# A change to a kernel

A Trainium2 kernel in raw Bass. Each change is traced through the code before it is run; then its result is given, and at the end why.

## The inputs

From the reference program:

~~~python
D_MODEL = 1024
BATCH = 1
SEQ = 2048
DEPTH = 1
DEC_BATCH = 1
DEC_SEQ = 64
PAST_LEN = 128
CHUNK = 64
MIX_WIDTH = D_MODEL
ATTN_WIDTH = MIX_WIDTH // 2
POOL_WIDTH = MIX_WIDTH - ATTN_WIDTH
HEAD_DIM = 64
N_HEADS = ATTN_WIDTH // HEAD_DIM
POOL_WINDOWS = (2, 4, 8, 16)
N_POOL_GROUPS = len(POOL_WINDOWS)
POOL_GROUP = POOL_WIDTH // N_POOL_GROUPS
POOL_HIST = max(POOL_WINDOWS) - 1
Q_BLOCK = 128
EPS = 1e-6
IN_COLS = 4 * ATTN_WIDTH + N_HEADS + 2 * POOL_WIDTH
kernel_name = "fox_pool_hybrid_stream_step"
_drawn_inputs = setup_inputs
def setup_inputs(seed: int = 0) -> dict:
    key = jax.random.key(seed)
    ks = jax.random.split(key, 20)
    f32 = jnp.float32
    D = D_MODEL
    nrm = lambda k, s: jax.random.normal(k, s, f32)
    return {
        "x_prompt": nrm(ks[0], (BATCH, SEQ, D)),
        "x_sample": nrm(ks[1], (DEC_BATCH, DEC_SEQ, D)),
        "c_prompt": nrm(ks[2], (BATCH, D)),
        "c_sample": nrm(ks[3], (DEC_BATCH, D)),
        "cache_k": nrm(ks[4], (DEPTH, DEC_BATCH, PAST_LEN, N_HEADS, HEAD_DIM)),
        "cache_v": nrm(ks[5], (DEPTH, DEC_BATCH, PAST_LEN, N_HEADS, HEAD_DIM)),
        "cache_logf": jax.nn.log_sigmoid(nrm(ks[6], (DEPTH, DEC_BATCH, PAST_LEN, N_HEADS)) + 2.0),
        "state_pool": nrm(ks[7], (DEPTH, DEC_BATCH, POOL_HIST, POOL_WIDTH)),
        "norm_g": 1.0 + 0.05 * nrm(ks[8], (DEPTH, D)),
        "w_ada": 0.3 * D ** -0.5 * nrm(ks[9], (DEPTH, D, 3 * D)),
        "b_ada": 0.02 * nrm(ks[10], (DEPTH, 3 * D)),
        "w_in": D ** -0.5 * nrm(ks[11], (DEPTH, D, IN_COLS)),
        "b_f": 0.1 * nrm(ks[12], (DEPTH, N_HEADS)),
        "w_pool": POOL_GROUP ** -0.5 * nrm(ks[13], (DEPTH, N_POOL_GROUPS, POOL_GROUP, POOL_GROUP)),
        "pool_scale": 1.0 + 0.1 * nrm(ks[14], (DEPTH, POOL_WIDTH)),
        "w_out": MIX_WIDTH ** -0.5 * nrm(ks[15], (DEPTH, MIX_WIDTH, D)),
        "final_g": 1.0 + 0.05 * nrm(ks[16], (D,)),
    }
def setup_inputs(seed=0):
    import zlib
    import numpy as np
    out = dict(_drawn_inputs(seed))
    spreads = {}
    factors = {'cache_k': 8.0, 'cache_v': 8.0, 'cache_logf': 8.0, 'state_pool': 8.0, 'pool_scale': 7.873}
    for name, (base, spread) in spreads.items():
        noise = np.random.default_rng([zlib.crc32(name.encode()), seed]).standard_normal(out[name].shape)
        drawn = base * np.exp(spread * noise) if base else spread * noise
        out[name] = __import__('jax').numpy.asarray(drawn.astype(out[name].dtype))
    for name, factor in factors.items():
        out[name] = (out[name] * factor).astype(out[name].dtype)
    return out
~~~

## The kernel

This version passes the check below. Parts that the changes do not touch are left out, as marked.

~~~python
from contextlib import ExitStack
import concourse.bass as bass
from concourse import mybir
F32 = mybir.dt.float32
F32R = mybir.dt.float32r
BF16 = mybir.dt.bfloat16
ALU = mybir.AluOpType
ACT = mybir.ActivationFunctionType
AX = mybir.AxisListType.X
P = 128
D = 1024
KT = D // P
# ... lines 13 to 18 stand in the diff
GROUPS = 4
WINDOWS = (2, 4, 8, 16)
HIST = 15
A = 512
T = SEQ + DEC
TC = T + PAST
# ... lines 25 to 31 stand in the diff
COL_U = COL_F + HEADS
COL_PG = COL_U + A
ROW_CP, ROW_CS, ROW_G, ROW_B, ROW_PS, NROWS = 0, 8, 16, 24, 48, 52
class Scope(ExitStack):
    def __init__(self, nc, tag):
        super().__init__()
        self.nc, self.tag = nc, tag
    def sb(self, name, shape, dt=F32):
        return self.enter_context(self.nc.sbuf_tensor(f"{self.tag}_{name}", shape, dt))
    def ps(self, name, shape, dt=F32):
        return self.enter_context(self.nc.psum_tensor(f"{self.tag}_{name}", shape, dt))
    def sem(self, name):
        return self.enter_context(self.nc.semaphore(f"{self.tag}_{name}"))
def raw(x):
    return x.bitcast(F32)
class Tile:
    def __init__(self, n, kind, g):
        self.n, self.kind, self.g = n, kind, g
        base = {"K": COL_K, "Q": COL_Q, "U": COL_U, "PG": COL_PG, "AG": COL_AG}[kind]
# ... lines 51 to 55 left out
        self.c0, self.n = CHUNKS[c]
class Use:
    def __init__(self, j, slots):
        self.j, self.slot, self.turn = j, j % slots, j // slots
# ... lines 60 to 63 left out
NT = NQ + 1
PARTS = [(p * 512, 512) for p in range(4)] + [(SEQ, DEC)]
NP = len(PARTS)
U_DEC = HIST + SEQ
U_ALL = U_DEC + HIST + DEC
VC = A + HEADS
ACC_RING, M_RING, F_RING, ROW_RING, HL_RING, D_RING = 5, 3, 2, 2, 2, 2
# ... lines 71 to 103 left out
M_USES = uses(lambda kind, x: kind in ("cache", "state", "f_sum", "f_turn", "k_rows", "mix", "tails"), M_RING)
# ... lines 105 to 125 left out
ROW_USES = {key: Use(j, ROW_RING) for key, j in ROW_EV.items()}
# ... lines 127 to 131 left out
def load_qk(sp, dram, bufs, h, landed, which=range(QK_PARTS)):
    pair, e = divmod(h, 2)
    lo, hi, top = e * DH, (e + 1) * DH, DH + 4
    q, k = dram["q"], dram["k"]
    qa, qb, ka, kb = bufs
# ... lines 137 to 142 left out
        dst, src = parts[n]
        sp.dma_start(raw(dst), src).then_inc(landed, 16)
def stage_project(nc, io, keep, dram):
    ODD = [1.0 / n for n in (15, 13, 11, 9, 7, 5, 3)]
    NM = NT * HEADS
    HALF = A // 2
    V_HALF = ((0, HALF + HEADS), (HALF + HEADS, VC))
    GATE_AT = 3
    with Scope(nc, "prj") as s:
# ... lines 152 to 156 left out
        st = s.sb("st", [P, 6, NT])
# ... lines 158 to 167 left out
        wphi, wplo, u, gsc, sa, sb_ = (keep[n] for n in ("wphi", "wplo", "u", "gsc", "sa", "sb"))
        dhi, dlo, of = keep["dhi"], keep["dlo"], keep["of"]
        lx, cum, fs, fhi, fr = (keep[n] for n in ("lx", "cum", "fs", "fhi", "fr"))
        with Scope(nc, "val") as a:
# ... lines 172 to 178 stand in the diff
            wraw = b.sb("wraw", [P, KT, P])
            whi, wlo = [None] * 2, [None] * 2
            for n in range(2):
                whi[n] = b.sb(f"whi{n}", [P, KT, P], F32R)
                wlo[n] = b.sb(f"wlo{n}", [P, KT, P], F32R)
            row = [b.sb(f"row{n}", [P, 512]) for n in range(ROW_RING)]
# ... lines 185 to 196 left out
        (rows_in, const, turned, cols_ok, silu_ok, m_full, m_row, m_col, ab, g_in, gb_in,
         g_full, g_ok, g_out, small_in, w_hi, w_lo, sq, var, rs, nr, xn_ok, xturn, hf_ok,
         hi_ok, lo_ok, v_full, vf_ok, vhi_ok, vlo_ok, cv_in) = (s.sem(n) for n in names)
        ada_in = [s.sem(f"ada_in{k}") for k in range(KT)]
        vw_in = [s.sem(f"vw_in{k}") for k in range(2)]
        x_in = [s.sem(f"x_in{n}") for n in range(2)]
# ... lines 203 to 212 stand in the diff
        hl_out = [s.sem(f"hl_out{n}") for n in range(HL_RING)]
        cols, ident = keep["cols"], keep["ident"]
        rows = ah[0:NROWS, KT - 1, 528:528 + P]
        slab = al[:, :, 0:2 * D]
        graw = ah[:, :, D:2 * D]
        vraw = ah[:, :, D - VC:D]
        QUAD = [slice(32 * n, 32 * n + 2) for n in range(4)]
# ... lines 220 to 222 left out
        pair = sc[:, :].rearrange("p (w k) -> p k w", w=2)
        win = io["w_in"][0].rearrange("(k p) n -> p k n", p=P)
        wada = io["w_ada"][0].rearrange("(k p) n -> p k n", p=P)
        GATE_SLOT = (GATE_AT + 2) % 2
# ... lines 227 to 305 left out
        def _(sp):
# ... lines 307 to 340 left out
            for kind, x in PROJECT_EVENTS:
# ... lines 342 to 392 left out
                elif kind == "tails":
                    use = ROW_USES["tails", x]
                    m_wait(sp, m_free, ("tails", x), 1)
                    dst = io["pool_prompt"][0, 0] if x == 0 else io["pool_sample"][0, 0]
# ... lines 397 to 399 left out
            sp.wait_ge(f_out, 16 * 22)
            for n in range(2):
                sp.wait_ge(hl_out[n], 32 * sum(1 for v in HL_USES.values() if v.slot == n))
                sp.wait_ge(row_out[n], 16 * sum(row_dmas(k) for k, v in ROW_USES.items() if v.slot == n))
# ... lines 404 to 420 stand in the diff
                    pool.memset(early[:, g, t:t + 1], w / min(t + 1, w)).then_inc(early_ok, 1)
            for t in range(NT):
                n = rows_of(t)
# ... lines 424 to 429 stand in the diff
                                   ALU.subtract).then_inc(wt_lo, 1)
        @block.tensor
        def _(pe):
            def turn(t):
# ... lines 434 to 441 left out
                for k in range(KT):
                    mm = pe.transpose(xps[b][:, k * P:k * P + n], xn[t % 2][0:n, k * P:(k + 1) * P], ident[0:n, 0:n])
                mm.then_inc(xturn, 1)
            def gate():
                pe.wait_ge(g_in, 64)
                pe.wait_ge(hf_ok, KT * (GATE_AT + 1))
                for k in range(KT):
                    for n in range(4):
                        cs = slice(n * 256, (n + 1) * 256)
                        mm = pe.matmul(xps[GATE_SLOT][QUAD[n], cs], pair[:, k, :], graw[:, k, cs],
                                       start=(k == 0), stop=(k == KT - 1))
                mm.then_inc(g_full, 1)
            def value(t):
# ... lines 455 to 459 left out
                for h, w, split in ((hhi, vhi_w, w_hi), (hhi, vlo_w, w_lo), (hlo, vhi_w, w_lo)):
                    if h is hlo:
                        pe.wait_ge(lo_ok, t + 1)
                    for k in range(KT):
                        if t == 0:
                            pe.wait_ge(split, k + 1 if h is hhi else KT)
                        for half, (a0, a1) in enumerate(V_HALF):
                            mm = pe.matmul(vps[t % 2][0:n, half, 0:a1 - a0], h[:, k, ts], w[:, k, a0:a1],
# ... lines 468 to 474 stand in the diff
                pe.wait_ge(ada_in[k], 16)
                for n in range(4):
                    mm = pe.matmul(ada[n][QUAD[n], :], pair[:, k, :], slab[:, k, n * 512:(n + 1) * 512],
# ... lines 478 to 482 left out
            for n in range(2 * KT):
                q = n // 4
                mm = pe.transpose(ada[q][:, n % 4 * 2:n % 4 * 2 + 2], mrow[q][:, n % 4 * P:(n % 4 + 1) * P], ident[QUAD[q], QUAD[q]])
# ... lines 486 to 608 left out
            def weights(n):
                act.wait_ge(wt_in, 16 * (n + 1))
                if n >= 2:
                    act.wait_ge(full, NCH * (n - 1))
                act.activation(whi[n % 2][:, :, :], wraw[:, :, :], ACT.Copy).then_inc(wt_hi, 1)
# ... lines 614 to 919 left out
        self.index, self.head, self.groups = index, head, groups
        self.rows = slice(4 * groups[0], 4 * groups[-1] + 4)
        self.pair, self.e = divmod(head, 2)
# ... lines 923 to 925 left out
        self.step, self.row, self.m, self.q0 = step, row, m, q0
        self.w0, self.k0, self.n, self.b = w0, k0, n, b
        self.mask0, self.last = mask0, last
class Piece:
    def __init__(self, step, c, row, m, part, w0, n):
        self.step, self.c, self.row, self.m, self.part, self.w0, self.n = step, c, row, m, part, w0, n
class Unit:
    def __init__(self, step, out, c, tile, w0, keys, q0, width, skip):
        self.step, self.out, self.c, self.tile, self.w0, self.keys = step, out, c, tile, w0, keys
        self.q0, self.width, self.skip, self.n = q0, width, skip, width - skip
        self.dec = tile >= NQ
        self.first = self.last = False
class Out:
    def __init__(self, step, q0, width):
        self.step, self.q0, self.width, self.cols = step, q0, width, slice(q0, q0 + width)
NR = NQ + 1
PIECE = 1024
STEP_GROUPS = ((0, 1), (2,), (3,))
NG = len(STEP_GROUPS)
STEPS = [Step(NG * h + n, h, groups) for h in range(HEADS) for n, groups in enumerate(STEP_GROUPS)]
BLOCKS, PIECES, UNITS, OUTS = [], [], [], []
# ... lines 947 to 957 left out
        for row in range(4 * c + 3, 4 * c - 1, -1):
# ... lines 959 to 976 left out
        u.first = n == 0 or st.units[n - 1].out is not u.out
        u.last = n == len(st.units) - 1 or st.units[n + 1].out is not u.out
        if u.last:
            u.out.last_unit = u
for _st in STEPS:
    plan(_st)
class Slice:
    def __init__(self, k):
# ... lines 985 to 1018 stand in the diff
            return max(at("value", x.last_unit.i), at("add", x.i - O_RING))
        if kind == "low":
            return at("high", x.i)
        if kind == "add":
# ... lines 1023 to 1037 stand in the diff
            return 275 + 83 * x.n // 100, 170
        if kind in ("w_high", "w_low"):
            return (930 if kind == "w_high" else 1130), 150
# ... lines 1041 to 1046 stand in the diff
        for _ in range(todo):
            best = None
            for (engine, kind), table in tables.items():
# ... lines 1050 to 1069 stand in the diff
    with Scope(nc, "att") as s:
        o_raw, o_lo = keep["o_raw"], keep["o_lo"]
        with Scope(nc, "ohi") as a:
            o_hi = a.sb("w", [P, KT, D], F32R)
        qk = [keep["qk"], (s.sb("qa1", [P, T], F32R), s.sb("qb1", [KQ, T], F32R),
                           s.sb("ka1", [P, TC], F32R), s.sb("kb1", [KQ, TC], F32R))]
        qa, qb, ka, kb = ([x[n] for x in qk] for n in range(4))
        with Scope(nc, "gat") as a:
            gate = a.sb("gate", [P, 2, D])
            st_ = a.sb("st", [P, 6, NT])
# ... lines 1080 to 1082 left out
        with Scope(nc, "zin") as a:
# ... lines 1084 to 1087 left out
            y = a.sb("y", [P, 2, D])
            o = a.sb("o", [P, 2, D])
            fg = a.sb("fg", [P, D])
            junk = a.sb("junk", [P, D], BF16)
# ... lines 1092 to 1102 stand in the diff
        ag = [s.sb(f"ag{n}", [P, 512]) for n in range(2)]
        zhi = [s.sb(f"zhi{n}", [P, 512], F32R) for n in range(2)]
        zlo = [s.sb(f"zlo{n}", [P, 512], F32R) for n in range(2)]
        sps = [s.ps(f"sps{n}", [P, 512]) for n in range(S_RING)]
        tps = [s.ps(f"tps{n}", [P, 512]) for n in range(T_RING)]
        ops = [s.ps(f"ops{n}", [P, 512]) for n in range(O_RING)]
# ... lines 1109 to 1125 stand in the diff
        full_h = (full0, full1)
        acc = [[sps[0], sps[1]], [tps[0], tps[1]]]
        W = [P] * NQ + [DEC]
        TOKENS = [0, 1, NQ] + list(range(2, NQ))
# ... lines 1130 to 1136 left out
        def weights(st, row, w0, n):
            at = {0: 512 * row, 1: 4 * 512 + (row % 4) * 1024, 2: (row % 4) * 1536, 3: (row % 4) * 2048, 4: 4 * 512 + 4 * 1024}[row // 4]
            at += ARENA - SIZES[st.index % NG] if st.index % 2 else 0
            return wts[0:DEC if row == NQ else P, at + w0:at + w0 + n]
        def rows_done(st):
            return sum(sum(b.last for b in x.blocks) for x in STEPS[:st.index + 1])
        def gates(out):
            return NS * out.step.pair + out.i % NS
# ... lines 1145 to 1158 left out
        def rec_out(sp, st):
            sp.wait_ge(rect_ok, st.index + 1)
            h, e, r, first = st.head, st.e, st.rows, 0 in st.groups
            at = rec_at(P * r.start)
# ... lines 1163 to 1169 stand in the diff
            for out in st.outs:
                n = gates(out)
                if n >= 2:
                    sp.wait_ge(g_lo, n - 1)
                sp.dma_start(ag[n % 2][:, 0:out.width], dram["ag"][st.pair, :, out.cols]).then_inc(rb_in[n % 2], 16)
                for e in range(2):
                    sp.dma_start(rb[n % 2][halves(e)[0], 0:out.width],
                                 dram["rden"][2 * st.pair + e, rec_at(out.q0):rec_at(out.q0) + out.width].partition_broadcast(DH)).then_inc(rb_in[n % 2], 16)
                if n >= 1:
                    gate_out(sp, n - 1)
# ... lines 1180 to 1184 left out
        def z_gate(t):
            order = [out.q0 for out in OUTS if out.step.pair == PAIRS - 1 and out.step.e == 1]
            return LAST + order.index(SEQ if t == NQ else 512 * (t // 4))
        def load_token(sp, i):
            t = TOKENS[i]
            b, n, c0, g = i % 2, W[t], t * P, z_gate(t)
# ... lines 1191 to 1200 left out
        def _(sp):
# ... lines 1202 to 1207 left out
            load_v(sp, 1)
            for st in STEPS:
                if st is STEPS[-1]:
                    sp.wait_ge(t_full, STEPS[-2].units[-1].i + 1)
# ... lines 1212 to 1217 stand in the diff
                    load_qk(sp, dram, qk[st.e], st.head + 2, qk_in[st.e])
                elif at == NG - 1 and st.head + 2 == HEADS:
                    sp.wait_ge(s_full, st.blocks[-1].i + 1)
                    for n in range(2):
                        k = slice(n * KT // 2, (n + 1) * KT // 2)
                        sp.dma_start(o_raw[:, k, :], wv[:, k, :]).then_inc(w_in, 16)
                elif at == 0 and st.head >= 1:
                    sp.wait_ge(val_ok, STEPS[st.index - 1].units[-1].i + 1)
                    if st.head < HEADS - 1:
                        load_v(sp, st.head + 1)
# ... lines 1228 to 1234 stand in the diff
            for i in range(2, len(TOKENS)):
                load_token(sp, i)
                if i == 3:
                    gate_out(sp, NS * PAIRS - 1)
            for n in range(2):
                sp.wait_ge(z_out[n], 32 * (NS * PAIRS // 2))
# ... lines 1241 to 1244 left out
        def _(pe):
            for kind, x in ORDER["PE"]:
                st = x.step
                h, e = st.head, st.e
                if kind == "score":
                    if x is BLOCKS[0]:
                        pe.wait_ge(keep["qk0_in"], QK)
                    elif h >= 1 and x is STEPS[NG * h].blocks[0]:
                        pe.wait_ge(qk_in[e], QK * (h // 2 + e))
                    if x.i >= S_RING:
                        pe.wait_ge(s_free, x.i - S_RING + 1)
# ... lines 1256 to 1271 stand in the diff
                    else:
                        for t in range(x.skip // P, 4):
                            mm = pe.transpose(bank[:, t * P:(t + 1) * P], weights(st, 4 * x.c + t, x.w0, P),
                                              keep["ident"][:, :])
                    mm.then_inc(t_full, 1)
                elif kind == "value":
                    if h == 0 and x.i in FIRST_UNITS:
                        c = FIRST_UNITS.index(x.i)
                        pe.wait_ge(v0_in[c], 16 * (3 if c == 0 else 1))
                    elif h >= 1 and x is STEPS[NG * h].units[0]:
# ... lines 1282 to 1288 stand in the diff
                        mm = pe.matmul(bank[:, x.skip:x.width], vt[e][0:x.keys, x.tile, :],
                                       part[b][0:x.keys, x.skip:x.width],
# ... lines 1291 to 1297 stand in the diff
                if i >= 2:
# ... lines 1299 to 1306 stand in the diff
                            out = acc[b][m][0:n, :]
                            pe.matmul(out, zh[b][:, k, 0:n], o_hi[:, k, cols], start=(k == 0), stop=False)
                            pe.matmul(out, zh[b][:, k, 0:n], o_lo[:, k, cols], start=False, stop=False)
                            mm = pe.matmul(out, zl[b][:, k, 0:n], o_hi[:, k, cols], start=False, stop=(k == KT - 1))
                        else:
                            pe.matmul(acc[b][m][:, :], zh[b][:, k, :], o_hi[:, k, cols], start=(k == 0), stop=False)
                            mm = pe.matmul(acc[b][m][:, :], zh[b][:, k, :], o_lo[:, k, cols], start=False, stop=(k == KT - 1))
# ... lines 1314 to 1316 left out
        def _(act):
            for kind, x in ORDER["ACT"]:
# ... lines 1319 to 1325 left out
                if kind == "exp":
                    act.wait_ge(row_ok, rows_done(st) - sum(b.last for b in st.blocks) + 1
                                + [b.row for b in st.blocks if b.last].index(x.row))
                    if x.i == st.pieces[0].i and st.index >= 2 * NG:
                        act.wait_ge(rec_ok, st.index - 2 * NG + 1)
# ... lines 1331 to 1336 stand in the diff
                        act.wait_ge(val_ok, x.i - W_RING + 1)
                    act.activation(whi[x.i % W_RING][0:x.keys, x.skip:x.width], tps[x.i % T_RING][0:x.keys, x.skip:x.width],
                                   ACT.Copy).then_inc(hi_ok, 1)
                elif kind == "out":
                    b = x.i % O_RING
                    main, low = halves(e)
# ... lines 1343 to 1379 left out
        def _(dve):
            for kind, x in ORDER["DVE"]:
                if kind == "w_low":
                    dve.wait_ge(w_hi, x.i + 1)
                    dve.tensor_tensor(o_lo[:, x.i, :], o_raw[:, x.i, :], raw(o_hi[:, x.i, :]), ALU.subtract).then_inc(w_lo, 1)
                    continue
                st = x.step if kind != "den" else x
                e = st.e
                if kind == "score":
# ... lines 1389 to 1398 stand in the diff
                elif kind == "low":
                    b = x.i % W_RING
                    dve.wait_ge(hi_ok, x.i + 1)
                    dve.tensor_tensor(wlo[b][0:x.keys, x.skip:x.width], tps[x.i % T_RING][0:x.keys, x.skip:x.width],
                                      raw(whi[b][0:x.keys, x.skip:x.width]), ALU.subtract).then_inc(lo_ok, 1)
                elif kind == "add":
# ... lines 1405 to 1407 left out
                    if st.pair >= 1:
                        dve.wait_ge(g_lo, gates(x) - NS + 1)
                    dve.tensor_tensor(att[main, x.cols], ops[b][main, 0:x.width], tmp[main, b, 0:x.width],
                                      ALU.add).then_inc(out_ok, 1)
# ... lines 1412 to 1430 stand in the diff
                which = 0 if t < NQ else 1
                r = [st_[0:n, j, i:i + 1] for j in range(6)]
                def residual(m):
                    cols = slice(m * 512, (m + 1) * 512)
# ... lines 1435 to 1439 left out
                for m in range(2):
                    cols = slice(m * 512, (m + 1) * 512)
# ... lines 1442 to 1477 left out
                if i < LAST_TILE:
                    if i >= 2:
                        dve.wait_ge(y_out[b], 16 * (i // 2))
                    dve.scalar_tensor_tensor(out=o[0:n, b, :], in0=y[0:n, b, :], scalar=r[4], in1=fg[0:n, :],
                                             op0=ALU.mult, op1=ALU.mult).then_inc(o_ok, 1)
                else:
# ... lines 1484 to 1508 stand in the diff
        ("k_prompt", (1, 1, SEQ, HEADS, DH)), ("v_prompt", (1, 1, SEQ, HEADS, DH)), ("logf_prompt", (1, 1, SEQ, HEADS)),
        ("pool_prompt", (1, 1, HIST, A)),
        ("k_sample", (1, 1, DEC, HEADS, DH)), ("v_sample", (1, 1, DEC, HEADS, DH)), ("logf_sample", (1, 1, DEC, HEADS)),
        ("pool_sample", (1, 1, HIST, A))]
_SCRATCH = {"v": [NQ + 2, P, HEADS * P], "k": [PAIRS, 2, P, TC], "q": [PAIRS, 2, P, T], "ag": [PAIRS, P, T],
            "fqp": [4, HEADS, SEQ], "fqd": [4, HEADS, DEC], "fkp": [4, HEADS, SEQ], "fkd": [4, HEADS, DEC + PAST],
            "gate": [2, D], "z": [2, KT, P, T], "rden": [HEADS, T + DEC]}
def build(nc, io):
# ... lines 1517 to 1526 stand in the diff
        with Scope(nc, "til") as b:
            keep["wphi"] = b.sb("wphi", [P, GROUPS, P], F32R)
            keep["wplo"] = b.sb("wplo", [P, GROUPS, P], F32R)
# ... lines 1530 to 1538 left out
            keep["sb"] = b.sb("sb", [P, HIST + 512])
# ... lines 1540 to 1545 left out
            keep["o_raw"] = a.sb("w", [P, KT, D])
        with Scope(nc, "olo") as a:
            keep["o_lo"] = a.sb("w", [P, KT, D], F32R)
# ... lines 1549 to 1558 left out
def kernel(**inputs):
# ... lines 1560 to 1564 left out
    for name in _IN:
        a = np.ascontiguousarray(inputs[name])
        arrays[f"in_{name}"] = a
        io[name] = nc.dram_tensor(f"in_{name}", a.shape, mybir.dt.from_np(a.dtype), kind="ExternalInput").ap()
    for name, shape in _OUT:
        io[name] = nc.dram_tensor(f"out_{name}", shape, F32, kind="ExternalOutput").ap()
# ... lines 1571 to 1573 left out
~~~

## The check

Each version is built for the chip and then run in the instruction-level simulator with its race detector on. The run must end, and the outputs must be finite and agree with the reference within bounds. A version can fail by a data race, a semaphore race, a deadlock, NaN or inf, wrong values, a read of memory that it has not written, or a refusal by the build. The simulator fills memory that was never written with NaN and refuses most reads of bytes that still belong to an earlier tile. The race detector takes semaphore waits and drains, with what follows from them, as order. Queue order serves between TensorE's matmuls and transposes, except in the row-tile case below; on another engine it does not order a compute instruction's write after an earlier compute instruction's read, whatever the distance. It also counts as data races, when nothing orders them, two engines on one PSUM bank and 32-partition quadrant, reads included; two matmuls from different row tiles of one tiling mode into one bank and quadrant; and two Pool instructions in which different Q7 cores both read or both write the same 16 partitions, the cores being counted from each operand's start partition. A wait on an engine's compute instruction covers its earlier compute instructions. Most reads of SBUF or PSUM bytes last written under another tensor's name are refused, padding included.

## Change 1, to the kernel above

~~~diff
--- before.py
+++ after.py
@@ -13,6 +13,7 @@
 SEQ = 2048
 DEC = 64
 PAST = 128
+MASK_COLS = DEC + 4 * P
 HEADS = 8
 DH = 64
 PAIRS = HEADS // 2
@@ -25,7 +26,7 @@
 NQ = SEQ // P
 EPS = 1e-6
 SCALE = 1.0 / 8.0
-MASKED = -1e30
+MASKED, LOWEST = -1e30, -3e38
 CHUNKS = [(0, 512), (512, 512), (1024, 512), (1536, 288), (1824, 288)]
 NCH = len(CHUNKS)
 COL_Q, COL_K, COL_V, COL_AG, COL_F = 0, A, 2 * A, 3 * A, 4 * A
@@ -172,7 +173,7 @@
             xt = a.sb("xt", [P, 2, D])
             xn = [keep["xn0"], a.sb("xn1", [P, D])]
             hf = a.sb("hf", [P, 2, D])
-            junk = a.sb("junk", [P, D], BF16)
+            junk = keep["junk"]
             vf = a.sb("vf", [P, 2, 512])
             vs = a.sb("vs", [P, 2, HEADS, P], F32R)
         with Scope(nc, "til") as b:
@@ -203,10 +204,10 @@
         v_out = [s.sem(f"v_out{n}") for n in range(2)]
         vs_out = [s.sem(f"vs_out{n}") for n in range(2)]
         names = ("wt_in", "wt_hi", "wt_lo", "full", "free_a", "free_d", "split_hi", "kf_ok", "m_done", "m_free", "wp_in", "wp_ok",
-                 "early_ok", "ck_in", "sp_in", "f_step", "f_exp", "f_ok", "f_hi", "f_part", "f_out",
+                 "early_ok", "masked", "ck_in", "sp_in", "f_step", "f_exp", "f_ok", "f_hi", "f_part", "f_out",
                  "d_step", "d_ok", "z_hi", "z_lo", "fill")
         (wt_in, wt_hi, wt_lo, full, free_a, free_d, split_hi, kf_ok, m_done, m_free, wp_in, wp_ok,
-         early_ok, ck_in, sp_in, f_step, f_exp, f_ok, f_hi, f_part, f_out,
+         early_ok, masked, ck_in, sp_in, f_step, f_exp, f_ok, f_hi, f_part, f_out,
          d_step, d_ok, z_hi, z_lo, fill) = (s.sem(f"t_{n}") for n in names)
         of_out = keep["of_out"]
         row_out = [s.sem(f"row_out{n}") for n in range(ROW_RING)]
@@ -404,17 +405,12 @@
         @block.gpsimd
         def _(pool):
             pool.memset(ident[:, :], 0.0).then_inc(const, 1)
-            pool.memset(keep["mask"][:, :], 0.0).then_inc(const, 1)
             pool.memset(one[:, :], 1.0).then_inc(const, 1)
-            pool.wait_ge(const, 3)
+            pool.wait_ge(const, 2)
             pool.affine_select(out=ident[:, :], in_=ident[:, :], compare_op=ALU.not_equal, fill=1.0, base=0,
                                pattern=[[-1, P]], channel_multiplier=1).then_inc(const, 1)
-            pool.affine_select(out=keep["mask"][:, :], in_=keep["mask"][:, :], compare_op=ALU.is_ge, fill=MASKED,
-                               base=0, pattern=[[-1, P]], channel_multiplier=1).then_inc(const, 1)
             pool.affine_select(out=tri[:, :], in_=one[:, :], compare_op=ALU.is_ge, fill=0.0,
                                base=0, pattern=[[1, P]], channel_multiplier=-1).then_inc(const, 1)
-            pool.wait_ge(const, 6)
-            pool.tensor_copy(keep["identb"][:, :], ident[:, :]).then_inc(const, 1)
             pool.memset(fx[:, :, :], 0.0).then_inc(fill, 1)
             for g, w in enumerate(WINDOWS):
                 for t in range(HIST + 1):
@@ -424,6 +420,12 @@
                 pool.wait_ge(hi_ok, t + 1)
                 pool.tensor_tensor(hlo[:, :, t * P:t * P + n], hf[:, t % 2, :].rearrange("p (k c) -> p k c", k=KT)[:, :, 0:n],
                                    raw(hhi[:, :, t * P:t * P + n]), ALU.subtract).then_inc(lo_ok, 1)
+            pool.wait_ge(sq, NT)
+            pool.memset(keep["mask"][:, :], 0.0).then_inc(masked, 1)
+            pool.wait_ge(masked, 1)
+            for c0, n in ((0, DEC), (DEC + 3 * P, P)):
+                pool.affine_select(out=keep["mask"][:, c0:c0 + n], in_=keep["mask"][:, c0:c0 + n], compare_op=ALU.is_ge, fill=MASKED,
+                                   base=0, pattern=[[-1, n]], channel_multiplier=1).then_inc(masked, 1)
             for t in TILES:
                 pool.wait_ge(wt_hi, t.n + 1)
                 pool.tensor_tensor(wlo[t.n % 2][:, :, :], wraw[:, :, :], raw(whi[t.n % 2][:, :, :]),
@@ -468,7 +470,7 @@
                                            start=(k == 0 and h is hhi and w is vhi_w), stop=(k == KT - 1 and h is hlo))
                 mm.then_inc(v_full, 1)
             pe.wait_ge(rows_in, 80)
-            pe.wait_ge(const, 4)
+            pe.wait_ge(const, 3)
             pe.transpose(ada[0][:, 0:NROWS], rows[:, :], ident[0:NROWS, 0:NROWS]).then_inc(turned, 1)
             pe.wait_ge(silu_ok, 1)
             for k in range(KT):
@@ -985,34 +987,59 @@
         self.i = k
 W_OUT = [Slice(k) for k in range(KT)]
 S_RING, T_RING, W_RING, O_RING = 3, 3, 6, 2
+F_UNITS = 2
+W_DVE = KT // 2
+POOL_UNITS = [u.i for u in UNITS if u.i % 4 == 3 and not u.dec and not u.skip and u.step.index < len(STEPS) - 1]
+GATED = [out for out in OUTS if out.step.e == 1]
+GATE_LAG = 6000
+def gate_step(st):
+    return st.index + (st.head < HEADS - 1)
+def dve_units(i):
+    return i + 1 - sum(j <= i for j in POOL_UNITS)
 LAST_PIECE = {u.i: max(p.i for p in u.step.pieces if p.c == u.c and (p.row == NQ) == u.dec and p.w0 <= u.w0) for u in UNITS}
 ROW_END = {(b.step.index, b.row): b.i for b in BLOCKS if b.last}
 NEVER = 1 << 40
 class Plan:
-    PRIORITY = {"PE": ("turn", "score", "value"), "ACT": ("out", "high", "exp", "w_high"), "DVE": ("low", "add", "score", "den", "w_low")}
+    PRIORITY = {"PE": ("turn", "value", "score"), "ACT": ("out", "high", "exp", "w_high"), "DVE": ("low", "add", "score", "den", "w_low"),
+                "POOL": ("p_high", "p_low", "g_lo", "g_z", "g_hi", "g_mul", "w_plow")}
     def __init__(self):
         self.end, self.next = {}, {}
-        self.free = {"PE": 0, "ACT": 0, "DVE": 0}
-        self.order = {"PE": [], "ACT": [], "DVE": []}
+        self.free = {"PE": 0, "ACT": 0, "DVE": 0, "POOL": 0}
+        self.order = {"PE": [], "ACT": [], "DVE": [], "POOL": []}
         self.short = False
-        self.tables = {"turn": UNITS, "value": UNITS, "high": UNITS, "low": UNITS, "out": OUTS, "add": OUTS, "exp": PIECES, "den": STEPS,
-                       "w_high": W_OUT, "w_low": W_OUT}
+        self.tables = {"turn": UNITS, "value": UNITS, "high": UNITS, "out": OUTS,
+                       "low": [u for u in UNITS if u.i not in POOL_UNITS], "p_high": [UNITS[i] for i in POOL_UNITS],
+                       "p_low": [UNITS[i] for i in POOL_UNITS], "g_mul": GATED, "g_hi": GATED, "g_z": GATED, "g_lo": GATED, "add": OUTS, "exp": PIECES, "den": STEPS,
+                       "w_high": W_OUT, "w_low": W_OUT[:W_DVE], "w_plow": W_OUT[W_DVE:]}
     def at(self, what, i):
         return self.end.get((what, i), NEVER) if i >= 0 else 0
+    def turned(self, i):
+        return self.at("high" if i in POOL_UNITS else "low", i)
+    def halved(self, i):
+        return self.at("p_low" if i in POOL_UNITS else "low", i)
     def arrived(self, x, c):
         return 3000 + 700 * c if x.step.head == 0 else 0
     def ready(self, engine, kind, x):
         at = self.at
         if kind == "turn":
-            return max(at("exp", LAST_PIECE[x.i]), at("low", x.i - T_RING))
+            return max(at("exp", LAST_PIECE[x.i]), self.turned(x.i - T_RING))
         if kind == "value":
-            return max(at("low", x.i), at("add", x.out.i - O_RING) if x.first else 0, self.arrived(x, x.c))
+            return max(self.halved(x.i), at("add", x.out.i - O_RING) if x.first else 0, self.arrived(x, x.c))
         if kind == "score" and engine == "PE":
             return at("copied", x.i - S_RING)
         if kind == "score":
             return max(at("score", x.i), at("turn", STEPS[x.step.index - 2].units[-1].i) if x.step.index >= 2 else 0)
         if kind == "high":
+            if x.i in POOL_UNITS:
+                r = POOL_UNITS.index(x.i)
+                return max(at("turn", x.i), at("p_low", POOL_UNITS[r - F_UNITS]) if r >= F_UNITS else 0)
             return max(at("turn", x.i), at("value", x.i - W_RING))
+        if kind == "p_high":
+            return max(at("high", x.i), at("value", x.i - W_RING))
+        if kind == "g_mul":
+            return max(at("add", x.i), at("den", gate_step(x.step)) + GATE_LAG)
+        if kind in ("p_low", "g_hi", "g_z", "g_lo"):
+            return at({"p_low": "p_high", "g_hi": "g_mul", "g_z": "g_hi", "g_lo": "g_z"}[kind], x.i)
         if kind == "exp":
             return at("copied", ROW_END[x.step.index, x.row])
         if kind == "out":
@@ -1023,15 +1050,18 @@
             return at("out", x.i)
         if kind == "w_high":
             return at("score", BLOCKS[-1].i)
-        if kind == "w_low":
+        if kind in ("w_low", "w_plow"):
             return at("w_high", x.i)
         return at("exp", x.pieces[-1].i)
     def cost(self, engine, kind, x):
         if kind == "turn":
             return 90 * (1 if x.dec else 4 - x.skip // P) + 20, 200
         if kind == "value" or (kind == "score" and engine == "PE"):
-            mask = 50 if kind == "score" and x.last else 0
-            return 24 + 6 * x.n // 7 + mask + (80 if self.short else 0), 200
+            return 24 + 9 * x.n // 10 + (80 if self.short else 0), 200
+        if kind == "w_plow":
+            return 2400, 150
+        if engine == "POOL":
+            return (650 if kind == "p_high" else 1300 if kind == "p_low" else 30 + 5 * x.width // 2), 130
         if kind in ("high", "out"):
             return 75 + 83 * (x.n if kind == "high" else x.width) // 100, 170
         if kind == "exp":
@@ -1041,6 +1071,11 @@
         if kind == "den":
             return 300, 130
         return (165 if kind == "score" and x.last else 65) + 207 * (x.width if kind == "add" else x.n) // 200, 130
+    def rank(self, engine, kind, x, t):
+        if engine != "PE" or kind != "score":
+            return self.PRIORITY[engine].index(kind)
+        waiting = sum(self.at("copied", i) > t for i in range(max(0, x.i - S_RING), x.i))
+        return -1 if waiting < 1 else 0.5 if waiting < 2 else 2
     def run(self):
         tables = {(e, k): self.tables.get(k, BLOCKS) for e, kinds in self.PRIORITY.items() for k in kinds}
         todo = sum(len(t) for t in tables.values())
@@ -1050,20 +1085,23 @@
                 n = self.next.get((engine, kind), 0)
                 if n < len(table):
                     begin = max(self.free[engine], self.ready(engine, kind, table[n]))
-                    key = (begin, self.PRIORITY[engine].index(kind))
+                    key = (begin, self.rank(engine, kind, table[n], begin))
                     if best is None or key < best[0]:
                         best = (key, engine, kind, table[n])
             (begin, _), engine, kind, x = best
             cost, latency = self.cost(engine, kind, x)
             self.free[engine] = begin + cost
             if engine == "PE":
-                self.short = kind == "turn" or (kind == "score" and x.last)
+                self.short = kind == "turn"
             name = "copied" if (engine, kind) == ("DVE", "score") else kind
             self.end[name, x.index if kind == "den" else x.i] = begin + cost + latency
             self.next[engine, kind] = self.next.get((engine, kind), 0) + 1
             self.order[engine].append((kind, x))
         return self.order
 ORDER = Plan().run()
+def mask_of(x):
+    at = 0 if x.row == NQ else DEC + 3 * P - x.mask0
+    return slice(at, at + x.n)
 def stage_finish(nc, io, keep, dram):
     KQ = DH + 4
     NB, NU, NO = len(BLOCKS), len(UNITS), len(OUTS)
@@ -1092,11 +1130,12 @@
         wts = s.sb("wts", [P, ARENA])
         whi = [s.sb(f"whi{n}", [P, 512], F32R) for n in range(W_RING)]
         wlo = [s.sb(f"wlo{n}", [P, 512], F32R) for n in range(W_RING)]
+        wf = [s.sb(f"wf{n}", [P, 512]) for n in range(F_UNITS)]
         top = s.sb("top", [P, 2, NR, 4])
         nm = s.sb("nm", [P, 2, NR])
         den = s.sb("den", [P, 2, NR, 2])
-        rec = s.sb("rec", [P, 2, NG, 32])
-        rec_t = s.sb("rec_t", [P, 2, NG, 32])
+        rec = s.sb("rec", [P, NG, 32])
+        rec_t = s.sb("rec_t", [P, NG, 32])
         tmp = s.sb("tmp", [P, 2, 512])
         att = s.sb("att", [P, T])
         rb = [s.sb(f"rb{n}", [P, 512]) for n in range(2)]
@@ -1109,17 +1148,17 @@
         qk_in = [s.sem(f"qk_in{e}") for e in range(2)]
         v_in = [s.sem(f"v_in{e}") for e in range(2)]
         names = ("s_full", "s_free", "row_ok", "exp_ok", "t_full", "hi_ok", "lo_ok", "val_ok", "low_out", "out_ok",
-                 "den_sum", "rec_zero", "rec_ok", "rect_ok", "g_mul", "g_hi", "g_z", "g_lo")
+                 "den_sum", "rec_zero", "rec_ok", "rect_ok", "p_hi", "p_ok", "g_mul", "g_hi", "g_z", "g_lo")
         (s_full, s_free, row_ok, exp_ok, t_full, hi_ok, lo_ok, val_ok, low_out, out_ok,
-         den_sum, rec_zero, rec_ok, rect_ok, g_mul, g_hi, g_z, g_lo) = (s.sem(n) for n in names)
+         den_sum, rec_zero, rec_ok, rect_ok, p_hi, p_ok, g_mul, g_hi, g_z, g_lo) = (s.sem(n) for n in names)
         rd_out, rb_in, z_out = ([s.sem(f"{n}{e}") for e in range(2)] for n in ("rd_out", "rb_in", "z_out"))
         QK, V = 16 * 10, 16 * 3
         NS, NRD = 5, 4 * NG
         v0_in = [s.sem(f"v0_in{c}") for c in range(4)]
         names = ("w_in", "w_hi", "w_lo", "p_in", "fg_in", "full0", "full1", "yg", "yr", "sq", "var", "rs", "nr", "o_ok",
-                 "d_low", "yd", "var0", "o_half", "o_half2", "y_last")
+                 "w_plo", "d_low", "yd", "var0", "o_half", "o_half2", "y_last")
         w_in, w_hi, w_lo, p_in, fg_in, full0, full1, yg, yr, sq, var, rs, nr, o_ok, \
-            d_low, yd, var0, o_half, o_half2, y_last = (s.sem(f"f_{n}") for n in names)
+            w_plo, d_low, yd, var0, o_half, o_half2, y_last = (s.sem(f"f_{n}") for n in names)
         z_in = [s.sem(f"z_in{n}") for n in range(2)]
         x_in = [s.sem(f"x_in{n}") for n in range(2)]
         y_out = [s.sem(f"y_out{n}") for n in range(2)]
@@ -1163,7 +1202,7 @@
             for b in range(4):
                 n = r.stop - r.start + (first and b < 2)
                 dst = dram["rden"][h, at:at + P * n].rearrange("(t b c) -> b t c", b=4, c=32)[b]
-                sp.dma_start(dst, rec_t[32 * b:32 * b + n, e, st.index % NG, :]).then_inc(rd_out[e], 16)
+                sp.dma_start(dst, rec_t[32 * b:32 * b + n, st.index % NG, :]).then_inc(rd_out[e], 16)
         def gate_in(sp, st):
             sp.wait_ge(rd_out[0], 16 * NRD * (st.pair + 1))
             sp.wait_ge(rd_out[1], 64 * (NG * st.pair + st.index % NG + 1))
@@ -1212,6 +1251,8 @@
                     load_token(sp, 0)
                     load_token(sp, 1)
                 rec_out(sp, st)
+                if st.index and STEPS[st.index - 1].e == 1 and gate_step(STEPS[st.index - 1]) == st.index:
+                    gate_in(sp, STEPS[st.index - 1])
                 at = st.index % NG
                 if at == NG - 1 and st.head + 2 < HEADS:
                     sp.wait_ge(s_full, st.blocks[-1].i + 1)
@@ -1228,7 +1269,7 @@
                     else:
                         for which in range(2):
                             sp.dma_start(gate[:, which, :], dram["gate"][which].partition_broadcast(P)).then_inc(p_in, 16)
-                if st.e == 1:
+                if st.e == 1 and gate_step(st) == st.index:
                     gate_in(sp, st)
             sp.wait_ge(t_full, NU)
             sp.dma_start(fg[:, :], io["final_g"].partition_broadcast(P)).then_inc(fg_in, 16)
@@ -1256,16 +1297,15 @@
                     bank = sps[x.i % S_RING]
                     q, k = slice(x.q0, x.q0 + x.m), slice(x.k0, x.k0 + x.n)
                     pe.matmul(bank[0:x.m, 0:x.n], qa[e][:, q], ka[e][:, k], start=True, stop=False)
-                    mm = pe.matmul(bank[0:x.m, 0:x.n], qb[e][:, q], kb[e][:, k], start=False, stop=not x.last)
-                    if x.last:
-                        mm = pe.matmul(bank[0:x.m, x.mask0:x.mask0 + x.m], keep["identb"][0:x.m, 0:x.m],
-                                       keep["mask"][0:x.m, 0:x.m], start=False, stop=True)
+                    mm = pe.matmul(bank[0:x.m, 0:x.n], qb[e][:, q], kb[e][:, k], start=False, stop=True)
                     mm.then_inc(s_full, 1)
                 elif kind == "turn":
                     need = max(p.i for p in st.pieces if p.c == x.c and (p.row == NQ) == x.dec and p.w0 <= x.w0)
                     pe.wait_ge(exp_ok, need + 1)
-                    if x.i >= T_RING:
-                        pe.wait_ge(lo_ok, x.i - T_RING + 1)
+                    if x.i - T_RING in POOL_UNITS:
+                        pe.wait_ge(hi_ok, x.i - T_RING + 1)
+                    elif x.i >= T_RING:
+                        pe.wait_ge(lo_ok, dve_units(x.i - T_RING))
                     bank = tps[x.i % T_RING]
                     if x.dec:
                         mm = pe.transpose(bank[0:x.keys, 0:DEC], weights(st, NQ, x.w0, x.keys), keep["ident"][0:DEC, 0:DEC])
@@ -1282,7 +1322,10 @@
                         pe.wait_ge(v_in[e], V * (h // 2 + e))
                     if x.first and x.out.i >= O_RING:
                         pe.wait_ge(out_ok, x.out.i - O_RING + 1)
-                    pe.wait_ge(lo_ok, x.i + 1)
+                    if x.i in POOL_UNITS:
+                        pe.wait_ge(p_ok, POOL_UNITS.index(x.i) + 1)
+                    else:
+                        pe.wait_ge(lo_ok, dve_units(x.i))
                     bank = ops[x.out.i % O_RING]
                     b = x.i % W_RING
                     for part in (whi, wlo):
@@ -1291,7 +1334,7 @@
                                        start=(x.first and part is whi), stop=(x.last and part is wlo))
                     mm.then_inc(val_ok, 1)
             pe.wait_ge(s_free, NB)
-            pe.wait_ge(lo_ok, NU)
+            pe.wait_ge(lo_ok, dve_units(NU - 1))
             for i, t in enumerate(TOKENS):
                 b, n = i % 2, W[t]
                 pe.wait_ge(z_in[b], 32 * (i // 2 + 1))
@@ -1299,8 +1342,10 @@
                     pe.wait_ge(yg, 2 * (i - 1))
                 turns = [(k, (0, 1)) for k in range(KT)] if i < LAST_TILE else [(k, (m,)) for m in range(2) for k in range(KT)]
                 for k, halves_ in turns:
-                    if i == 0:
+                    if i == 0 and k < W_DVE:
                         pe.wait_ge(w_lo, k + 1)
+                    elif i == 0:
+                        pe.wait_ge(w_plo, k - W_DVE + 1)
                     for m in halves_:
                         cols = slice(m * 512, (m + 1) * 512)
                         if t < NQ:
@@ -1331,6 +1376,12 @@
                     w = weights(st, x.row, x.w0, x.n)
                     act.activation(w, w, ACT.Exp, bias=nm[0:x.m, e, x.row:x.row + 1],
                                    accum_out=den[0:x.m, e, x.row, x.part:x.part + 1]).then_inc(exp_ok, 1)
+                elif kind == "high" and x.i in POOL_UNITS:
+                    r = POOL_UNITS.index(x.i)
+                    act.wait_ge(t_full, x.i + 1)
+                    if r >= F_UNITS:
+                        act.wait_ge(p_ok, r - F_UNITS + 1)
+                    act.activation(wf[r % F_UNITS][:, :], tps[x.i % T_RING][:, :], ACT.Copy).then_inc(hi_ok, 1)
                 elif kind == "high":
                     act.wait_ge(t_full, x.i + 1)
                     if x.i >= W_RING:
@@ -1389,10 +1440,12 @@
                     dve.wait_ge(s_full, x.i + 1)
                     if x is st.blocks[0] and st.index >= 2:
                         dve.wait_ge(t_full, STEPS[st.index - 2].units[-1].i + 1)
-                    dve.tensor_scalar(weights(st, x.row, x.w0, x.n), sps[x.i % S_RING][0:x.m, 0:x.n],
-                                      1.0, None, ALU.mult, ALU.max,
-                                      accum_out=top[0:x.m, e, x.row, x.b:x.b + 1]).then_inc(s_free, 1)
-                    if x.last:
+                    w, src, most = weights(st, x.row, x.w0, x.n), sps[x.i % S_RING][0:x.m, 0:x.n], top[0:x.m, e, x.row, x.b:x.b + 1]
+                    if not x.last:
+                        dve.tensor_scalar(w, src, 1.0, None, ALU.mult, ALU.max, accum_out=most).then_inc(s_free, 1)
+                    else:
+                        dve.tensor_tensor_reduce(w, src, keep["mask"][0:x.m, mask_of(x)], 1.0, LOWEST, ALU.add, ALU.max,
+                                                 accum_out=most).then_inc(s_free, 1)
                         dve.wait_ge(s_free, x.i + 1)
                         dve.tensor_reduce(nm[0:x.m, e, x.row:x.row + 1], top[0:x.m, e, x.row, 0:x.b + 1], AX, ALU.max,
                                           negate=True).then_inc(row_ok, 1)
@@ -1412,19 +1465,20 @@
                 elif kind == "den":
                     r = x.rows
                     dve.wait_ge(exp_ok, x.pieces[-1].i + 1)
-                    if x.index % NG == 0 and x.head >= 2:
-                        dve.wait_ge(rd_out[e], 16 * NRD * (x.head // 2))
                     if x.index % NG >= 1:
                         dve.tensor_tensor(den[:, e, r, 0], den[:, e, r, 0], den[:, e, r, 1], ALU.add).then_inc(den_sum, 1)
                         dve.wait_ge(den_sum, 2 * x.head + x.index % NG)
                     at, n = x.index % NG, r.stop - r.start
                     if x.index == 0:
                         dve.wait_ge(rec_zero, 1)
+                    elif x.index >= NG:
+                        dve.wait_ge(rect_ok, x.index - NG + 1)
+                        dve.wait_ge(rd_out[1 - e], 64 * (NG * ((x.head - 1) // 2) + at + 1))
                     if at == 0:
-                        dve.reciprocal(rec[0:DEC, e, at, n:n + 1], den[0:DEC, e, NQ:NR, 0])
-                    dve.reciprocal(rec[:, e, at, 0:n], den[:, e, r, 0]).then_inc(rec_ok, 1)
+                        dve.reciprocal(rec[0:DEC, at, n:n + 1], den[0:DEC, e, NQ:NR, 0])
+                    dve.reciprocal(rec[:, at, 0:n], den[:, e, r, 0]).then_inc(rec_ok, 1)
                     dve.wait_ge(rec_ok, x.index + 1)
-                    dve.transpose(rec_t[:, e, at, :], rec[:, e, at, :]).then_inc(rect_ok, 1)
+                    dve.transpose(rec_t[:, at, :], rec[:, at, :]).then_inc(rect_ok, 1)
             dve.wait_ge(p_in, 32)
             for i, t in enumerate(TOKENS):
                 b, n = i % 2, W[t]
@@ -1484,25 +1538,43 @@
                     dve.tensor_scalar(o[0:n, b, 0:512], o[0:n, b, 0:512], r[4], None, ALU.mult).then_inc(o_half, 1)
         @block.gpsimd
         def _(pool):
-            pool.memset(rec[:, :, :, :], 0.0).then_inc(rec_zero, 1)
-            for out in OUTS:
-                if out.step.e == 0:
+            pool.memset(rec[:, :, :], 0.0).then_inc(rec_zero, 1)
+            for kind, x in ORDER["POOL"]:
+                if kind in ("p_high", "p_low"):
+                    r, b = POOL_UNITS.index(x.i), x.i % W_RING
+                    if kind == "p_high":
+                        pool.wait_ge(hi_ok, x.i + 1)
+                        if x.i >= W_RING:
+                            pool.wait_ge(val_ok, x.i - W_RING + 1)
+                        pool.tensor_copy(whi[b][:, :], wf[r % F_UNITS][:, :]).then_inc(p_hi, 1)
+                    else:
+                        pool.wait_ge(p_hi, r + 1)
+                        pool.tensor_tensor(wlo[b][:, :], wf[r % F_UNITS][:, :], raw(whi[b][:, :]), ALU.subtract).then_inc(p_ok, 1)
                     continue
-                pair, cols = out.step.pair, out.cols
-                n = gates(out)
-                hi, lo = zhi[n % 2][:, 0:out.width], zlo[n % 2][:, 0:out.width]
-                a, r = ag[n % 2][:, 0:out.width], rb[n % 2][:, 0:out.width]
-                pool.wait_ge(rb_in[n % 2], 48 * (n // 2 + 1))
-                pool.tensor_tensor(a, a, r, ALU.mult).then_inc(g_mul, 1)
-                pool.wait_ge(out_ok, out.i + 1)
-                pool.wait_ge(g_mul, n + 1)
-                if n >= 2:
-                    pool.wait_ge(z_out[n % 2], 32 * (n // 2))
-                pool.tensor_tensor(hi, a, att[:, cols], ALU.mult).then_inc(g_hi, 1)
-                pool.tensor_tensor(r, a, att[:, cols], ALU.mult).then_inc(g_z, 1)
-                pool.wait_ge(g_hi, n + 1)
-                pool.wait_ge(g_z, n + 1)
-                pool.tensor_tensor(lo, r, raw(hi), ALU.subtract).then_inc(g_lo, 1)
+                if kind == "w_plow":
+                    pool.wait_ge(w_hi, x.i + 1)
+                    pool.tensor_tensor(o_lo[:, x.i, :], o_raw[:, x.i, :], raw(o_hi[:, x.i, :]), ALU.subtract).then_inc(w_plo, 1)
+                    continue
+                n, cols = gates(x), x.cols
+                hi, lo = zhi[n % 2][:, 0:x.width], zlo[n % 2][:, 0:x.width]
+                a, r = ag[n % 2][:, 0:x.width], rb[n % 2][:, 0:x.width]
+                if kind == "g_mul":
+                    pool.wait_ge(rb_in[n % 2], 48 * (n // 2 + 1))
+                    pool.tensor_tensor(a, a, r, ALU.mult).then_inc(g_mul, 1)
+                elif kind == "g_hi":
+                    pool.wait_ge(out_ok, x.i + 1)
+                    pool.wait_ge(g_mul, n + 1)
+                    if n >= 2:
+                        pool.wait_ge(z_out[n % 2], 32 * (n // 2))
+                    pool.tensor_tensor(hi, a, att[:, cols], ALU.mult).then_inc(g_hi, 1)
+                elif kind == "g_z":
+                    pool.wait_ge(out_ok, x.i + 1)
+                    pool.wait_ge(g_mul, n + 1)
+                    pool.tensor_tensor(r, a, att[:, cols], ALU.mult).then_inc(g_z, 1)
+                else:
+                    pool.wait_ge(g_hi, n + 1)
+                    pool.wait_ge(g_z, n + 1)
+                    pool.tensor_tensor(lo, r, raw(hi), ALU.subtract).then_inc(g_lo, 1)
 _IN = ["x_prompt", "x_sample", "c_prompt", "c_sample", "cache_k", "cache_v", "cache_logf", "state_pool",
        "norm_g", "w_ada", "b_ada", "w_in", "b_f", "w_pool", "pool_scale", "w_out", "final_g"]
 _OUT = [("y_prompt", (1, SEQ, D)), ("y_sample", (1, DEC, D)),
@@ -1517,10 +1589,13 @@
     dram = {n: nc.dram_tensor(f"scratch_{n}", s, F32, kind="Internal").ap() for n, s in _SCRATCH.items()}
     with Scope(nc, "keep") as s:
         keep = {
-            "ident": s.sb("ident", [P, P]), "identb": s.sb("identb", [P, P], BF16), "mask": s.sb("mask", [P, P], BF16),
+            "ident": s.sb("ident", [P, P]),
             "cols": s.sb("cols", [P, NROWS]),
             "shift": s.sb("shift", [P, KT, 2]), "scale": s.sb("scale", [P, KT, 2]),
         }
+        with Scope(nc, "sqr") as a:
+            keep["junk"] = a.sb("junk", [P, D], BF16)
+        keep["mask"] = s.sb("mask", [P, MASK_COLS])
         with Scope(nc, "val") as a:
             keep["vhi_w"] = a.sb("vhi_w", [P, KT, VC], F32R)
             keep["vlo_w"] = a.sb("vlo_w", [P, KT, VC], F32R)
~~~

### Trace

1. Hunks in order.
- `MASK_COLS` = 64 + 512 = 576; `LOWEST` is added.
- `junk` moves to `keep`; semaphore `masked` is added.
- The Pool prologue drops the mask and `identb` instructions, so `const` counts fall. The mask is built after `sq` reaches `NT`.
- The PE wait on `const` goes from 4 to 3.
- Plan: `POOL_UNITS`, `dve_units`, `gate_step`, a POOL order, new costs, `rank`, `mask_of`.
- `wf` (2 x 2 KiB) is added; `rec` and `rec_t` lose the `e` axis; semaphores `p_hi`, `p_ok`, `w_plo`.
- SP: `gate_in` is delayed one step, except for head 7.
- PE: the mask matmul goes; waits on `lo_ok` are renumbered; waits on `p_ok` and `w_plo` come in.
- ACT copies pool units to `wf`. DVE masks with `tensor_tensor_reduce`; the `den` waits change.
- Pool follows `ORDER["POOL"]`.
- `keep`: `junk` sits in a closed scope, and fp32 `mask` is allocated after it.

2. `const`. Before: ident memset 1, mask 2, one 3, ident select 4, mask select 5, tri 6, identb 7. Now: 1, 2, ident select 3, tri 4. The PE wait of 3 is the ident select. The wait that orders a reader of `tri` after its select is not in the diff; the consumer lines are left out, and the verdict does not rest on them.

3. `mask` over `junk`. `junk` takes 2048 bytes and is freed; `mask` takes 576 x 4 = 2304 bytes at the same place. Is the memset ordered after the last `junk` write? `pool.wait_ge(sq, NT)` precedes it; the incrementer of `sq` is left out, 17 tiles match `NT`. The memset writes all 576 columns under the name `mask`, and `wait_ge(masked, 1)` orders both selects after it. The selects cover columns 0:64 and 448:576, with all 128 partitions and the same core per partition.

4. `mask_of`. For a prompt row with `mask0` = 384, n = 512: columns 64:576, triangle at offset 384. With `mask0` = 0, n = 128: 448:576. For the decode row `at` = 0, so the triangle lies at block columns 0:64 and zeros follow. That is right only if the decode block's `mask0` is 0 (new keys first, cache after). `plan` is left out. The operands are one PSUM input and one SBUF input, which is legal.

5. PSUM ring `tps`, pool unit i. ACT reads `tps[i % 3]` and increments `hi_ok`; no DVE read follows. Turn i+3 waits `hi_ok >= i+1`; every unit still has one `high` in order, so the count is right. For other units `dve_units(j)` counts non-pool units up to j: with unit 7 pooled, `dve_units(8)` = 8, met by the lows of 0 to 6 and 8. The final `dve_units(NU - 1)` is the total, and the last step has no pool units.

6. `wf`, `whi`, `wlo`. ACT write r waits `p_ok >= r-1`, the `p_low` of r-2, which covers that unit's `p_high`. `p_high` waits `hi_ok` and `val_ok >= i-5`. `p_low` waits `p_hi >= r+1`, so the `wlo` write follows the same `val_ok` wait. PE `value` waits `p_ok`. Non-decode, no-skip units fill all 512 columns, so the whole-tile reads are of written bytes.

7. `rec`/`rec_t` shared. Index 3 (head 1, at 0, e 1) waits `rect_ok >= 1` and `rd_out[0] >= 64`. Index 6 (head 2) waits `rd_out[1] >= 64`. Index 10 (head 3, at 1) waits `rd_out[0] >= 64*(3+1+1)` = 320, the fifth step on e = 0, which is index 7. The numbers name the right step. Can other increments meet them? `rec_out(0)` is issued after `rect_ok >= 1`, and `rec_out(1)` after `rect_ok >= 2`, with no printed wait on `rd_out[0]` between them. Eight DMAs can thus be in flight on `rd_out[0]`, and 64 can be filled by DMAs of steps 0, 1 and 2 mixed. The Trainium skill, "DMA: Bandwidth & Descriptors", states that with several DMAs on one semaphore a later DMA's completions can fill an earlier count. The removed wait was `16 * NRD * (head // 2)` = 192, a whole head, which nothing else could fill.

8. Is this new in kind? `gate_in` waited `rd_out[1] >= 64*(...)` before, but on SP, after `rec_out(st)` and before the next one was issued, so the value was exact. Two things change. First, the DVE wait of 64 at index 3 comes after three `rec_out` groups may have been issued: `den` 3 follows transposes 0 to 2, and SP can issue `rec_out(1)`, `rec_out(2)` without observing 64. Printed SP waits between them are `rect_ok`, `s_full`, `val_ok`; none follows from `rd_out[0]`. So 64 is a partial count among unordered increments.

9. Delayed `gate_in`. For step 3 it is now called in iteration 4, after `rec_out(sp, 4)`, and waits `rd_out[1] >= 64*(0+0+1)` = 64 with eight DMAs issued on `rd_out[1]`. SP itself has issued the second group before waiting for the first. No earlier wait on `rd_out[1]` for 64 precedes: the DVE one is at index 6. The `rb` loads then read `dram["rden"]` of step 3 behind an ambiguous count. This holds in program order on every schedule.

10. Pool gates. `g_mul` n rewrites `ag` after `rb_in`; SP loads n wait `g_lo >= n-1`. `g_z` writes `r`, which `g_mul` read, behind `g_mul >= n+1`. The delay keeps `gate_in` order: steps 20 (in iteration 21, before 21 itself), 21, 22, 23. The DVE `add` wait `g_lo >= gates(x) - NS + 1` is not in the plan's readiness; step 5's gates come in iteration 6, while the matching adds belong to step 8, so no cycle shows in the printed lines.

11. `w_low` covers k 0 to 3 on `w_lo`; `w_plow` covers 4 to 7 on `w_plo`, waited as `k - 3`. Both readers wait `w_hi`. Space grows by about 4 KiB plus 1.8 KiB for the mask; the total cannot be formed.

12. Weighing. The firm finding is `rd_out`: the DVE wait for 64 at index 3 on `rd_out[0]` and the SP wait for 64 on `rd_out[1]` issued after a second group of DMAs. A detector that refuses to credit such a wait could instead report the `rec_t` overwrite or `rden` read as a data race; an unseen `const` wait or lack of space could come earlier. The forecast is a semaphore race on `rd_out`.

Verdict before the run: it fails with a semaphore race (chance of passing: 17 in 100).

### Result

The version failed with a semaphore race.

~~~text
SemaphoreRace: DVE (I-13596) waits for semaphore $205 att_rd_out0 >= 64, which can be met by SP (I-6501) (incremented it to 16), SP (I-6502) (incremented it to 32), SP (I-6503) (incremented it to 48), SP (I-6504) (incremented it to 64) and also by SP (I-6511) (incremented it to 144), SP (I-6512) (incremented it to 160), SP (I-6513) (incremented it to 176), SP (I-6514) (incremented it to 192): on hardware the wait may pass after either.
~~~

## Trying a fix

Steps 7 and 8 found it: DVE's `att_rd_out0 >= 64` is meant for step 0's DMAs (I-6501 to I-6504), but step 2's (I-6511 to I-6514) can fill it. Ordering each group behind the previous one in `rec_out` also cures `rd_out[1]` in `gate_in`, without more semaphores.

~~~diff
--- before.py
+++ after.py
@@ -1199,4 +1199,6 @@
             sp.wait_ge(rect_ok, st.index + 1)
             h, e, r, first = st.head, st.e, st.rows, 0 in st.groups
+            if h >= 2 or not first:
+                sp.wait_ge(rd_out[e], 64 * (NG * st.pair + st.index % NG))
             at = rec_at(P * r.start)
             for b in range(4):
~~~

The new SP wait counts exactly the groups already issued on `rd_out[e]`: 64 before step 1, 128 before step 2, 192 before step 6. Every later increment then follows those that DVE or `gate_in` counted, so each threshold names one set. SP waits only for its own issued DMAs, so no cycle is added. No space or semaphore is added. What remains is a second fault hidden behind this one, such as a Pool order or a left-out wait. Chance of passing: 74 in 100.

The patched version passed the check.

The run confirms that the `rd_out` race is gone and no second fault hid behind it; the patched version was not run on a chip. The patch is a cure: a later group is issued only after the earlier ones on its semaphore have landed. It gives up the overlap of successive `rec_out` groups of one head, and holds back the loads that SP issues after them. The other hunks were not tested alone.

## Why change 1 failed

The rule that decides the case: an increment that a wait did not count must be ordered after the wait, or after the increments that it counted. The Trainium skill, "DMA: Bandwidth & Descriptors", states that a later DMA's completions can fill an earlier one's count on a shared semaphore.

Before the change, DVE asked for a head's full 192, and SP ran `gate_in` before issuing the next group.

On a chip the transpose could overwrite `rec_t` under an unfinished DMA and spoil `rden` (not run).

The trace in hindsight. Steps 7 and 8 decided it. Step 8's list of SP waits is too long: the only printed wait between the first three `rec_out` groups is `rect_ok`, since the `s_full` wait follows `rec_out` of step 2 and the `val_ok` wait needs `st.head >= 1`. Step 10's "20 (in iteration 21, before 21 itself)" is false: step 20 is head 6 with `e` 0 and has no `gate_in`; the last delayed call is for step 17, in iteration 18. Step 11's account of the growth leaves out `rec` and `rec_t`, which lose their `e` axis and together shrink by 768 bytes per partition. Step 12 ranked step 9's fault, the delayed `gate_in` waiting for `rd_out[1] >= 64` with eight DMAs issued, equal; no run reports it, and the patched version closes it by ordering the second group after the first. Steps 2, 3 and 4 rested on left-out lines; the patched version keeps those hunks and passes, which settles the order of the reader of `tri`, the `sq` count, the decode `mask0` and space for the check.

To carry over. When a buffer loses an axis or a wait moves so that a DMA semaphore is waited at a smaller or later count, check whether a later group can be in flight on it at that point. If it can, issue the later group behind that wait or behind another wait for the earlier ones, wait for a count that takes in the later group too, or give the slot its own semaphore.
